# A change to a kernel

A Trainium2 kernel in Tile. Each change is traced through the code before it is run; then its result is given, and at the end why.

## The inputs

From the reference program:

~~~python
D_MODEL = 1024
BATCH = 1
SEQ = 256
DEPTH = 2
GRID_W = 64
CTX_LEN = 256
NORM_EPS = 1e-6
N_BRANCH = 3
D_BRANCH = D_MODEL
D_RNN = D_BRANCH
LRU_BLOCKS = 8
LRU_BLOCK_W = D_RNN // LRU_BLOCKS
LRU_C = 8.0
RNN_CONV = 4
D_HYENA = D_BRANCH
HYENA_ORDER = 2
HYENA_SHORT = 3
HYENA_BANDS = 16
HYENA_EMB = 2 * HYENA_BANDS + 1
HYENA_FFN = 64
HYENA_MIN_DECAY = 3.07
HYENA_MAX_DECAY = 15.35
D_SSM = D_BRANCH
SSM_HEAD_DIM = 64
SSM_HEADS = D_SSM // SSM_HEAD_DIM
SSM_GROUPS = 2
SSM_STATE = 128
SSM_CONV = 4
SSM_CHUNK = 128
D_XBC = D_SSM + 2 * SSM_GROUPS * SSM_STATE
D_FF = -(-8 * D_MODEL // (3 * 256)) * 256
IN_SIZES = (D_RNN, D_RNN, (HYENA_ORDER + 1) * D_HYENA, D_SSM, D_XBC + 2 * SSM_HEADS, N_BRANCH * D_MODEL)
D_IN = sum(IN_SIZES)
kernel_name = 'hybrid_rglru_hyena_ssd_prefix_block'
~~~

The reference program's inputs, by name, type and shape:

~~~text
x: float32 [1, 256, 1024]
c: float32 [1, 1024]
ctx: float32 [1, 256, 1024]
c_ctx: float32 [1024]
w_mod: float32 [2, 1024, 6144]
b_mod: float32 [2, 6144]
norm_mix: float32 [2, 1024]
norm_ffn: float32 [2, 1024]
w_in: float32 [2, 1024, 10784]
rnn_conv_w: float32 [2, 4, 1024]
rnn_conv_b: float32 [2, 1024]
rnn_gate_a_w: float32 [2, 2, 8, 128, 128]
rnn_gate_a_b: float32 [2, 2, 1024]
rnn_gate_x_w: float32 [2, 2, 8, 128, 128]
rnn_gate_x_b: float32 [2, 2, 1024]
rnn_lambda: float32 [2, 2, 1024]
hy_short_w: float32 [2, 3, 3072]
hy_short_b: float32 [2, 3072]
hy_w1: float32 [2, 33, 64]
hy_b1: float32 [2, 64]
hy_w2: float32 [2, 64, 64]
hy_b2: float32 [2, 64]
hy_w3: float32 [2, 64, 4096]
hy_freq: float32 [2, 64]
hy_decay: float32 [2, 4096]
hy_bias: float32 [2, 2, 1024]
ssm_conv_w: float32 [2, 4, 1536]
ssm_conv_b: float32 [2, 1536]
ssm_a_log: float32 [2, 2, 16]
ssm_dt_bias: float32 [2, 2, 16]
ssm_d: float32 [2, 16]
ssm_norm: float32 [2, 1024]
w_branch: float32 [2, 3, 1024, 1024]
w_out: float32 [2, 1024, 1024]
w_up: float32 [2, 1024, 5632]
w_down: float32 [2, 2816, 1024]
final_norm: float32 [1024]
~~~

## The kernel

This version passes the check below. Parts that the changes do not touch are left out, as marked.

~~~python
import math
from contextlib import ExitStack
import numpy as np
import concourse.bass as bass
import concourse.tile as tile
from concourse import mybir
F32 = mybir.dt.float32
F32R = mybir.dt.float32r
AF = mybir.ActivationFunctionType
ALU = mybir.AluOpType
PSUM = bass.MemoryType.PSUM
DRAM = bass.MemoryType.DRAM
P = 128
DEPTH = 2
NEG = -1.0e30
DEBUG = False
SPLIT_LAG = 4
D = 1024
KT = D // P
NTOK = 256
T = 2 * NTOK
GW = 64
GR = NTOK // GW
EPS = 1e-6
NFF = 22
FF_PARTS = ((0, 8), (8, 8), (16, 6))
LRU_C = 8.0
MT_RX, MT_RG, MT_Z, MT_P1, MT_P2, MT_SZ, MT_X, MT_B, MT_C, MT_GT, MT_DT = 0, 8, 16, 24, 32, 40, 48, 56, 58, 60, 84
NMT = 85
COLS = (
    ("norm_mix", KT), ("norm_ffn", KT), ("b_mod", 6 * KT),
    ("rnn_conv_w", 4 * KT), ("rnn_conv_b", KT), ("rnn_gate_a_b", 2 * KT), ("rnn_gate_x_b", 2 * KT),
    ("rnn_lambda", 2 * KT), ("hy_short_w", 3 * 3 * KT), ("hy_short_b", 3 * KT), ("hy_bias", 2 * KT),
    ("ssm_conv_w", 4 * 12), ("ssm_conv_b", 12), ("ssm_norm", KT),
    ("hy_b1", 1), ("hy_b2", 1), ("hy_freq", 1), ("dt_bias", 1),
)
COL_OFF = {}
_o = 0
for _n, _w in COLS:
    COL_OFF[_n] = (_o, _w)
    _o += _w
NCOL = _o
TABLES = {AF.Exp: "exp", AF.Tanh: "exp", AF.Sigmoid: "sigmoid", AF.Sqrt: "sqrt", AF.Gelu_apprx_tanh: "gelu",
          AF.Silu: "silu", AF.Sin: "sin"}
class Flow:
    def __init__(self, blk):
        self.b = blk
        self.tiles = []
        self.pos = self.ndma = self.nsplit = 0
        self.gens = []
        self.res = {}
        self.raw = {}
        self.split = {}
        self.held = set()
    def add(self, key, src, spans, n, kt=KT, need=None):
        self.tiles.append((key, src, spans, n, kt, need))
    def spawn(self, gen):
        self.gens.append([gen, 0])
        return gen
    def mark(self, key, val=True):
        self.res[key] = val
    def prefetch(self):
        b = self.b
        nd, ns = b.ring
        end = len(self.tiles)
        while self.nsplit < min(self.pos + ns, end):
            while self.ndma < min(self.nsplit + nd, end):
                src, kt = self.tiles[self.ndma][1], self.tiles[self.ndma][4]
                st = b.t(b.wp, [P, KT, P], "wst", bufs=nd)
                b.nc.sync.dma_start(out=st[:, 0:kt], in_=src)
                self.raw[self.ndma] = st
                self.ndma += 1
            kt = self.tiles[self.nsplit][4]
            st = self.raw.pop(self.nsplit)
            hi = b.t(b.wp, [P, KT, P], "whi", F32R, bufs=ns)
            lo = b.t(b.wp, [P, KT, P], "wlo", F32R, bufs=ns)
# ... lines 77 to 86 left out
    def gens_step(self):
        for g in list(self.gens):
            w = g[1]
            if isinstance(w, int):
                if w > 1:
                    g[1] = w - 1
                    continue
            elif w not in self.res:
                continue
            while True:
                if not isinstance(w, int):
                    val = self.res[w]
                else:
# ... lines 100 to 108 left out
                g[1] = w
                if isinstance(w, int) or w not in self.res:
                    break
    def busy(self, gens):
        live = [g[0] for g in self.gens]
        return any(g in live for g in gens)
    def drain(self, gens):
        n = 0
        if DEBUG:
            print("drain", self.b.l, self.pos, [(g[0].__name__, g[1]) for g in self.gens])
        while self.busy(gens):
            self.gens_step()
            n += 1
            assert n < 1000, [g[1] for g in self.gens]
        if DEBUG:
            print('   steps', n)
    def tile(self, m=1):
        b = self.b
        self.prefetch()
        todo = [[], []]
        keys = []
        for i in range(self.pos, self.pos + m):
            key, _, spans, n, kt, need = self.tiles[i]
            idle = 0
            while len(self.held) > 2 or (need is not None and need not in self.res):
                self.gens_step()
                idle += 1
                assert idle < 300, ([(g[0].__name__, g[1]) for g in self.gens], self.held)
            if idle and DEBUG:
                print("bubble", b.l, key, idle)
            hi, lo = self.split.pop(i)
            ps = b.t(b.ps_mm, [P, T], "mm")
            keys.append((key, ps))
            for x, (o, e, view, rhi, rlo) in enumerate(spans):
                out = view(ps[:, o:e])
                for k in range(kt):
                    todo[x].append((out, hi, k, rhi, k == 0, False))
                    todo[x].append((out, hi, k, rlo, False, False))
                for k in range(kt):
                    todo[x].append((out, lo, k, rhi, False, k == kt - 1))
        todo = todo[0] + todo[1]
        parts = (3 if n > NTOK else 2) * m
        step = -(-len(todo) // parts)
        for i in range(0, len(todo), step):
            self.gens_step()
            for out, w, k, r, st, sp in todo[i:i + step]:
                b.mm(out, w[:, k], r(k), start=st, stop=sp)
        for key, ps in keys:
            self.res[key] = ps
            self.held.add(key)
        self.pos += m
    def run(self, key):
        while True:
            k = self.tiles[self.pos][0]
            self.tile()
            if k == key:
                return
class Block:
    def __init__(self, tc, a, out, es):
        self.tc = tc
        self.nc = tc.nc
        self.a = a
        self.out = out
        self.es = es
        self.f = Flow(self)
        self.ring = (3, 2)
        self.l = 0
        self.table, self.before, self.group = None, [], []
    def pool(self, name, bufs=1, space=None, es=None):
        es = es or self.es
        if space is None:
            return es.enter_context(self.tc.tile_pool(name=name, bufs=bufs))
        return es.enter_context(self.tc.tile_pool(name=name, bufs=bufs, space=space))
    @staticmethod
    def t(pool, shape, tag, dt=F32, bufs=None):
        return pool.tile(list(shape), dt, tag=tag, name=tag, bufs=bufs)
    def mm(self, out, lhsT, rhs, start=True, stop=True):
        self.nc.tensor.matmul(out=out, lhsT=lhsT, rhs=rhs, start=start, stop=stop)
    def tr(self, out, in_):
        n = in_.shape[0]
        self.nc.tensor.transpose(out, in_, self.ident[0:n, 0:n])
    def act(self, out, in_, func=AF.Identity, bias=None, scale=None):
        kw = {}
        if bias is not None:
            kw["bias"] = bias
        if scale is not None:
            kw["scale"] = scale
        ins = self.nc.scalar.activation(out=out, in_=in_, func=func, **kw).ins
        table = TABLES.get(func)
        if table is None:
            return
        if table != self.table:
            self.table, self.before, self.group = table, self.group, []
        for name in self.group[:1] or self.before:
            self.tc.add_manual_dep(ins, name,
                                   mybir.DependencyInfo(mybir.DependencyClass.NoSync, mybir.DependencyReason.DATA),
                                   reason="activation table order")
        self.group.append(ins.name)
    def tt(self, out, in0, in1, op, eng=None):
        (eng or self.nc.vector).tensor_tensor(out=out, in0=in0, in1=in1, op=op)
    def stt(self, out, in0, scalar, in1, op0, op1):
        self.nc.vector.scalar_tensor_tensor(out=out, in0=in0, scalar=scalar, in1=in1, op0=op0, op1=op1)
    def ts(self, out, in0, s1, op0, s2=None, op1=None):
        if op1 is None:
            self.nc.vector.tensor_scalar(out=out, in0=in0, scalar1=s1, scalar2=None, op0=op0)
        else:
            self.nc.vector.tensor_scalar(out=out, in0=in0, scalar1=s1, scalar2=s2, op0=op0, op1=op1)
    def col(self, name, i=0, n=1, rows=P):
        o, w = COL_OFF[name]
        return self.pp[:rows, o + i:o + i + n]
    def pc(self):
        return self.t(self.ps_c, [P, T], "c")
    def setup(self):
        nc, a, t = self.nc, self.a, self.t
        self.cp = self.pool("cp")
        self.base = self.pool("base")
        self.ps_mm = self.pool("ps_mm", 3, PSUM)
        self.ps_a = self.pool("ps_a", 2, PSUM)
        self.ps_b = self.pool("ps_b", 1, PSUM)
        self.ps_c = self.pool("ps_c", 2, PSUM)
        self.dram = self.pool("dram", 1, DRAM)
        cp = self.cp
        cs = t(cp, [P, 2 * KT], "cs")
# ... lines 232 to 257 left out
    def add_in(self, mt, key, lo=0, perm=False):
# ... lines 259 to 262 left out
        for s, e in spans:
            cm = perm and s >= NTOK
            def pick(name, s=s, e=e, cm=cm):
                def f(k):
                    v = getattr(self, name)[:, k, s:e]
                    return v.rearrange("p (r w) -> p w r", r=GR) if cm else v
                return f
# ... lines 270 to 272 left out
    def add_plain(self, key, src, n, rhi, rlo, kt=KT, need=None, cut=False):
        spans = [(0, n, lambda o: o, rhi, rlo)]
        if cut and n > NTOK:
            spans = [(s, s + NTOK, lambda o: o, lambda k, s=s: rhi(k)[:, s:s + NTOK], lambda k, s=s: rlo(k)[:, s:s + NTOK])
                     for s in range(0, n, NTOK)]
        self.f.add(key, src, spans, n, kt, need)
# ... lines 279 to 281 left out
        def load(i):
            if i < len(todo):
                st = self.t(self.wm, [P, KT * P], "wm", bufs=self.nwm)
                self.wmq.dma_start(out=st, in_=self.a["w_mod"][l, todo[i][0], todo[i][1]])
                sts.append(st)
# ... lines 287 to 312 left out
    def rms_r(self, sq_sum, n, f=1.0, keep=True):
# ... lines 314 to 321 left out
        for b in range(nb):
            self.mm(ps[:, b * P:b * P + P], rc[:, b:b + 1].to_broadcast([P, P]), self.ident)
        if not keep:
            return ps
        r = self.t(self.base, [P, T], "nr")
        self.act(r[:, 0:n], ps[:, 0:n])
        return r
    def sqrt_table(self):
        self.act(self.t(self.base, [P, 1], "dummy"), self.epsc, AF.Sqrt)
    def sq_acc(self, acc, k, xs):
        for s, x in enumerate(xs):
            sl = slice(s * NTOK, s * NTOK + NTOK)
            if k == 0:
                self.act(acc[:, sl], x, AF.Square)
            else:
                sq = self.t(self.base, [P, T], "btmp", bufs=3)
                self.act(sq[:, sl], x, AF.Square)
                self.tt(acc[:, sl], acc[:, sl], sq[:, sl], ALU.add)
    def g_sumsq(self, x, acc):
        yield 6
        for k in range(KT):
            self.sq_acc(acc, k, [x[0][:, k], x[1][:, k]])
            yield 1
# ... lines 345 to 373 left out
    def silu2(self, out, x):
        n = x.shape[-1]
        th = self.t(self.ssd_pool, [P, T], "th")
        self.act(th[:, 0:n], x, AF.Tanh, scale=0.5)
        self.stt(out, th[:, 0:n], 1.0, x, ALU.add, ALU.mult)
    def conv(self, u, ps, w0, wstep, wname, bcol, taps):
        c = lambda k: self.col(wname, w0 + k * wstep)
        self.act(u, ps, AF.Identity, bias=bcol, scale=c(taps[0][0]))
        uv = u.rearrange("p (s n) -> p s n", n=NTOK)
        pv = ps.rearrange("p (s n) -> p s n", n=NTOK)
        for k, sh in taps[1:]:
            if sh < 0:
                o, i = uv[:, :, -sh:], pv[:, :, 0:NTOK + sh]
            else:
                o, i = uv[:, :, 0:NTOK - sh], pv[:, :, sh:]
            self.stt(o, i, c(k), o, ALU.mult, ALU.add)
    TAPS4 = ((2, 0), (1, -1), (0, -2), (3, 1))
    TAPS3 = ((1, 0), (0, -1), (2, 1))
    def ssd_start(self, last):
        nc, a, t, pl = self.nc, self.a, self.t, self.ssd_pool
        self.yc = (2, 3) if last else (0, 1, 2, 3)
        self.y0 = self.yc[0] * P
        self.ny = len(self.yc) * P
        reset = self.rt("u0", 64)
        nc.gpsimd.dma_start(out=reset, in_=a["reset"])
        self.reset = reset
        mst = self.rt("u1", cols=2 * P + 32)
        nc.gpsimd.dma_start(out=mst, in_=a["masksel"])
        maskr = t(pl, [P, 2, P], "maskr", F32R)
        sel = t(pl, [P, 32], "sel", F32R)
        nc.vector.tensor_copy(maskr.rearrange("p a b -> p (a b)"), mst[:, 0:2 * P])
        nc.vector.tensor_copy(sel, mst[:, 2 * P:2 * P + 32])
        self.maskr, self.sel = maskr, sel
        av = t(pl, [P, 64], "av")
        nc.gpsimd.dma_start(out=av, in_=a["a_log"][self.l].partition_broadcast(P))
        self.act(av, av, AF.Exp)
        self.av = av
        dsk = t(pl, [P, 16], "dsk")
        nc.gpsimd.dma_start(out=dsk, in_=a["ssm_d"][self.l].partition_broadcast(P))
        self.dsk = dsk
        nh = t(self.cp, [P, KT], "nh", bufs=2)
        self.ts(nh, self.col("ssm_norm", 0, KT), 0.5, ALU.mult)
        self.nh = nh
        self.btok = t(pl, [P, 2, 4, P], "btok")
        self.cb = t(pl, [P, 2, self.ny], "cb")
        self.yacc = t(self.base, [P, T], "nacc")
        self.ct, self.xt, self.yi, self.zs = {}, {}, {}, {}
        y = [t(self.base, [P, KT, NTOK], "yc")]
        if not last:
            y.append(t(self.base, [P, KT, NTOK], "yl"))
        self.ys = y
    def rt(self, tag, rows=P, cols=T):
        return self.t(self.rg_pool, [P, T], tag)[0:rows, 0:cols]
    def g_dt(self):
        nc, t, pl = self.nc, self.t, self.ssd_pool
# ... lines 429 to 481 left out
        self.dtt, self.stk, self.dec, self.ea, self.nega, self.wst = dtt, stk, dec, ea, nega, wst
        self.f.mark(("dtok", self.l))
    def g_bc(self, g):
        t, pl, y0, ny = self.t, self.ssd_pool, self.y0, self.ny
# ... lines 486 to 505 left out
        self.ct[g] = cc
        self.f.mark(("bcok", self.l, g))
    def g_x(self, j):
        t, pl = self.t, self.ssd_pool
# ... lines 510 to 522 left out
        self.act(self.xt[g][:, :, jj * P:jj * P + P], pt.rearrange("p (c n) -> p c n", c=4), scale=0.5)
        self.f.mark(("xok", self.l, j))
    def g_z(self, j):
        if j > 1:
            yield ("gdone", self.l, j - 2)
        ps = yield ("Z", j)
        zs = self.t(self.ssd_pool, [P, self.ny], "zs", bufs=2)
        self.silu2(zs, ps[:, 0:self.ny])
        self.f.mark(("zok", self.l, j), zs)
    def g_states(self, g):
        nc, t, pl, yc, y0 = self.nc, self.t, self.ssd_pool, self.yc, self.y0
# ... lines 534 to 546 left out
        def weigh(n):
            for d in range(2):
                c = order[d][n]
                x = t(pl, [P, 512], "xw", bufs=2)
                self.tt(hd(x), hd(xt[:, c]), sc(self.wst, c, d), ALU.mult, eng=nc.gpsimd)
                xw[d] = x
# ... lines 553 to 558 left out
        for n in range(4):
            for d in range(2):
                c = order[d][n]
                if n and c in yc:
                    pin = self.pc()
                    self.mm(pin, self.ct[g][:, c * P - y0:c * P - y0 + P], h[d])
# ... lines 565 to 580 left out
            yield 1
        self.f.mark(("yiok", self.l, g))
    def g_heads(self, g):
        t, pl, yc, y0, ny = self.t, self.ssd_pool, self.yc, self.y0, self.ny
        nyc = len(yc)
        yield ("yiok", self.l, g)
        xt, yi = self.xt[g], self.yi[g]
        units = [(jj, e, d) for jj in range(4) for e in range(2) for d in range(2)]
        em, py, xd = {}, {}, {}
        def weigh(jj, d):
            x = t(pl, [P, nyc, P], "xd", bufs=3)
            h = d * 32 + 8 * g + 2 * jj
            self.tt(x.rearrange("p c (h e) -> p c h e", h=2),
                    xt[:, yc[0]:, jj * P:jj * P + P].rearrange("p c (h e) -> p c h e", h=2),
                    self.dtt[:, yc[0]:, h:h + 2].unsqueeze(3).to_broadcast([P, nyc, 2, 64]), ALU.mult,
                    eng=self.nc.gpsimd)
            xd[jj, d] = x
        weigh(0, 0)
        for i in range(len(units) + 2):
            if i >= 2:
                jj, e, d = units[i - 2]
                if e == 0 and d == 0:
                    p = t(self.ps_b, [P, T], "b")
                    py[jj] = p
                    for c in range(nyc):
                        self.mm(p[:, c * P:c * P + P], yi[:, c, jj * P:jj * P + P], self.ident, start=(c == 0), stop=False)
                m = em.pop(i - 2)
                for c in range(nyc):
                    self.mm(py[jj][e * 64:e * 64 + 64, c * P:c * P + P], xd[jj, d][:, c, e * 64:e * 64 + 64],
                            m[:, c * P:c * P + P], start=False, stop=(d == 1 and c == nyc - 1))
                if e == 1 and d == 1:
                    zs = yield ("zok", self.l, 4 * g + jj)
                    self.gate(4 * g + jj, py[jj], zs)
                    self.f.mark(("gdone", self.l, 4 * g + jj))
            if i < len(units):
                jj, e, d = units[i]
                if e == 0 and d == 0:
                    weigh(jj, 1)
                if e == 0 and d == 1 and jj < 3:
                    weigh(jj + 1, 0)
                h = 2 * (4 * g + jj) + e
                hx = d * 32 + h
                pr = t(self.ps_a, [P, T], "a")
                ix = d * 16 + h
                self.mm(pr[:, 0:ny], self.sel[:, ix:ix + 1].to_broadcast([P, P]), self.stk[:, y0:T],
                        start=True, stop=False)
                self.mm(pr[:, 0:ny].rearrange("p (c n) -> p c n", n=P), self.identr,
                        self.maskr[:, d].unsqueeze(1).to_broadcast([P, nyc, P]), start=False, stop=True)
                m = t(pl, [P, ny], "em", bufs=3)
                em[i] = m
                for c in yc:
                    o = c * P - y0
                    self.act(m[:, o:o + P], pr[:, o:o + P], AF.Exp, bias=self.nega[:, c, hx:hx + 1])
            if 1 <= i <= len(units):
                m = em[i - 1]
                self.tt(m, m, self.cb[:, g], ALU.mult)
            yield 1
        self.f.mark(("hdone", self.l, g))
    def gate(self, j, yt, zs):
        ys = []
# ... lines 641 to 650 left out
        if j == KT - 1:
            self.f.mark(("yok", self.l))
    def lru_prep(self):
        t = self.t
# ... lines 655 to 665 left out
    def g_lru(self, last, yout):
        nc, t, pl, l = self.nc, self.t, self.rg_pool, self.l
# ... lines 668 to 670 left out
        for pr in range(KT // 2):
            js = (2 * pr, 2 * pr + 1)
            gws, us = [], []
            for e, j in enumerate(js):
                gw = t(pl, [P, 4, P], f"gw{e}")
                gp.dma_start(out=gw, in_=self.a["gate_w"][l, j])
                gws.append(gw)
            for e, j in enumerate(js):
                ps = yield ("rx", j)
                u = self.rt(f"u{e}")
# ... lines 681 to 683 left out
            rr, ii, aa = [], [], []
            for e, j in enumerate(js):
                r = t(pl, [P, 2, T], f"r{e}")
                i = t(pl, [P, 2, T], f"i{e}")
# ... lines 688 to 690 left out
                        self.mm(ps, gws[e][:, g + d], us[e])
                        self.act(out[:, d], ps, AF.Sigmoid, bias=self.col(name, d * KT + j))
                rr.append(r)
                ii.append(i)
            yield 1
            for e in range(2):
                self.tt(ii[e], ii[e], us[e].unsqueeze(1).to_broadcast([P, 2, T]), ALU.mult, eng=gp)
            for e, j in enumerate(js):
                av = [self.rt(f"w{e}"), None]
                for d in (1, 0):
                    q = d * KT + j
                    if d == 0:
                        av[1] = self.rt(f"u{e}")
                    a = av[1 - d]
                    self.act(a, rr[e][:, d], AF.Exp, scale=self.c8[:, q:q + 1])
                    self.act(rr[e][:, d], rr[e][:, d], AF.Tanh, scale=self.ch[:, q:q + 1])
                    yield 1
                aa.append((av[1], av[0]))
            pgs = []
            for j in js:
                ps = yield ("rg", j)
                pgs.append(ps)
            gls = []
            for e in range(2):
                gl = t(pl, [P, n], "gl", bufs=2)
                self.act(gl, pgs[e][:, 0:n], AF.Gelu_apprx_tanh)
                gls.append(gl)
            for e in range(2):
                self.act(rr[e], rr[e], AF.Sqrt)
            yield 1
            for e, j in enumerate(js):
                r, i = rr[e], ii[e]
                for d in range(2):
                    self.stt(r[:, d], aa[e][d], 1.0, r[:, d], ALU.add, ALU.mult)
                self.tt(i, i, r, ALU.mult)
                yield 1
                h, av = r[:, 0], aa[e][0]
                nc.vector.tensor_tensor_scan(out=h, data0=av, data1=i[:, 0], initial=0.0, op0=ALU.mult, op1=ALU.add)
                h, av = r[:, 1], aa[e][1]
                for s in range(2):
                    sl = slice(s * NTOK, s * NTOK + NTOK)
                    ini = 0.0 if s == 0 else h[:, 0:1]
                    nc.vector.tensor_tensor_scan(out=h[:, sl][:, ::-1], data0=av[:, sl][:, ::-1],
                                                 data1=i[:, 1, sl][:, ::-1], initial=ini, op0=ALU.mult, op1=ALU.add)
                self.tt(r[:, 0, y0:T], r[:, 0, y0:T], r[:, 1, y0:T], ALU.add, eng=gp)
                yield 1
                self.tt(gls[e], gls[e], r[:, 0, y0:T], ALU.mult)
                gp.dma_start(out=yout[j][:, 0:n], in_=gls[e])
    def g_hy_start(self):
        nc, a, t, pl = self.nc, self.a, self.t, self.hy_pool
        inv = t(pl, [P, 4, P], "inv")
        nc.gpsimd.dma_start(out=inv, in_=a["inv"])
        fst = t(pl, [P, 4, P], "t1")
        nc.gpsimd.dma_start(out=fst, in_=a["fwd"])
        fhi = t(pl, [P, 4, P], "fhi", F32R)
        flo = t(pl, [P, 4, P], "flo", F32R)
        self.inv, self.fhi, self.flo = inv, fhi, flo
        self.ks = {}
        for i in range(4):
            self.load_ks(i // 2, i % 2)
        yield 5
        self.act(fhi, fst)
        self.tt(flo, fst, fhi.bitcast(F32), ALU.subtract)
    def sin_rr(self, x, q, outs):
        big = 12582912.0
        self.ts(q, x, 1.0 / (2.0 * math.pi), ALU.mult)
        self.ts(q, q, big, ALU.add)
        self.ts(q, q, big, ALU.subtract)
        for c in (6.28125, 1.93500518798828125e-3, 3.0199159819567529e-7):
            self.stt(x, q, -c, x, ALU.mult, ALU.add)
        lim = 3.1415925
        self.ts(x, x, lim, ALU.min, -lim, ALU.max)
        for o in outs:
            self.act(o, x, AF.Sin)
    def g_filters(self, l, fp, sets):
        nc, a, t = self.nc, self.a, self.t
        col = lambda name: self.pps[l][:64, COL_OFF[name][0]:COL_OFF[name][0] + 1]
        emb = t(fp, [33, NTOK], "emb")
        self.wmq.dma_start(out=emb, in_=a["emb"])
        w1 = t(fp, [33, 64], "w1")
        self.wmq.dma_start(out=w1, in_=a["hy_w1"][l])
        w2 = t(fp, [64, 64], "w2")
        self.wmq.dma_start(out=w2, in_=a["hy_w2"][l])
        kbas = t(fp, [P, 5, P], "kbas")
        nc.gpsimd.dma_start(out=kbas, in_=a["kbas"])
        h2 = t(fp, [P, 2, NTOK], "h2")
        fr = col("hy_freq")
        x, q, h1 = (sets[0][0][i][0:64, 0:NTOK] for i in range(3))
        ps = self.pc()
        self.mm(ps[0:64, 0:NTOK], w1, emb)
        self.ts(x, ps[0:64, 0:NTOK], col("hy_b1"), ALU.add, fr, ALU.mult)
        yield 2
        self.sin_rr(x, q, [h1])
        yield 2
        ps = self.pc()
        self.mm(ps[0:64, 0:NTOK], w2, h1)
        self.ts(x, ps[0:64, 0:NTOK], col("hy_b2"), ALU.add, fr, ALU.mult)
        nc.vector.memset(h2, 0.0)
        yield 2
        self.sin_rr(x, q, [h2[0:64, 0], h2[64:128, 1]])
        yield 2
        def work(i):
            for jp in range(i, KT // 2, len(sets)):
                if i:
                    yield 1
                yield from self.filt(l, jp, fp, kbas, h2, *sets[i])
        self.fgens = [self.f.spawn(work(i)) for i in range(len(sets))]
    def slots(self):
        w = [self.t(self.base, [P, KT, T], tag) for tag in ("hhi", "hlo")]
        return [w[i // KT][:, i % KT] for i in range(11)], w[1][:, 3:KT], self.ps_c, "c"
    def filt(self, l, jp, fp, kbas, h2, sl, ks, pool, ptag):
        nc, t = self.nc, self.t
        gp = nc.gpsimd
        pc = lambda: t(pool, [P, T], ptag)
        hv = {(ti, d): sl[2 * ti + d] for ti in range(2) for d in range(2)}
        acc, s0, dcs = sl[4], sl[5], sl[6:8]
        dcy, w3 = sl[8:10], sl[10]
        q = gp
        q.dma_start(out=w3, in_=self.a["hy_w3"][l, jp])
        for d in range(2):
            q.dma_start(out=dcy[d], in_=self.a["hy_decay"][l, jp, d * 512:d * 512 + 512].partition_broadcast(P))
        yield 2
        for n, (d, ti) in enumerate(((0, 0), (0, 1), (1, 0), (1, 1))):
            dc = dcs[n % 2]
            self.act(dc, dcy[d], AF.Exp, scale=self.tneg[:, ti:ti + 1])
            ps = pc()
            self.mm(ps, h2[:, d, ti * P:ti * P + P], w3)
            h = hv[ti, d]
            if ti == 0:
                self.stt(h, ps, self.maska, dc, ALU.mult, ALU.mult)
            else:
                self.tt(h, ps, dc, ALU.mult)
            yield 1
            if n == 0:
                self.act(acc, h, AF.Abs)
            else:
                self.act(dc, h, AF.Abs)
                self.tt(acc, acc, dc, ALU.add)
        a0, a1, b0, b1 = hv[0, 0], hv[0, 1], hv[1, 0], hv[1, 1]
        s1, d0, d1 = dcs[0], dcs[1], b0
        self.tt(s0, a0, a1, ALU.add)
        self.tt(d0, a0, a1, ALU.subtract, eng=gp)
        self.tt(s1, b0, b1, ALU.add)
        self.tt(d1, b0, b1, ALU.subtract, eng=gp)
        yield 1
        pt = pc()
        for b in range(4):
            self.mm(pt[:, b:b + 1], acc[:, b * P:b * P + P], self.ones[:, 0:1])
            self.mm(pt[:, 4 + b:5 + b], w3[:, b * P:b * P + P], h2[:, 0, 0:1])
        kc = self.kcol[l][:, jp]
        inv, cb, k0 = kc[:, 0:4], kc[:, 4:8], kc[:, 8:12]
        self.act(k0, pt[:, 4:8])
        self.act(inv, pt[:, 4:8], AF.Abs)
        self.tt(inv, inv, pt[:, 0:4], ALU.add)
        nc.vector.reciprocal(out=inv, in_=inv)
        self.tt(cb, inv, k0, ALU.mult)
        o, _ = COL_OFF["hy_bias"]
        hb = self.pps[l][:, o:o + 2 * KT].rearrange("p (o j) -> p o j", o=2)[:, :, 2 * jp:2 * jp + 2]
        self.tt(cb.rearrange("p (o j) -> p o j", o=2), cb.rearrange("p (o j) -> p o j", o=2), hb, ALU.add)
        sp, sm, dm, dp = a0, s0, a1, b0
        self.tt(sp, s0, s1, ALU.add)
        self.tt(sm, s0, s1, ALU.subtract)
        self.tt(dm, d0, d1, ALU.subtract, eng=gp)
        self.tt(dp, d0, d1, ALU.add, eng=gp)
        yield 2
        for n, src in enumerate((sp, sm, sp, dm, dp)):
            ps = pc()
            self.mm(ps, kbas[:, n], src)
            self.act(ks[:, n], ps)
            yield 1
        q.dma_start(out=self.kd[l, jp], in_=ks)
    def load_ks(self, jp, o):
        k = self.t(self.hy_pool, [P, 5, 256], f"ks{o}", bufs=2)
        self.nc.gpsimd.dma_start(out=k, in_=self.kd[self.l, jp][:, :, o * 256:o * 256 + 256])
        self.ks[jp, o] = k
    def g_part(self, u, n, js, w):
        t, pl = self.t, self.hy_pool
        m = None
        if u > 1:
            yield ("udone", self.l, u - 2)
        for e, j in enumerate(js):
            ps = yield ("hy", n, j)
            if m is None:
                m = t(pl, [P, 2, NTOK], f"hp{n}", bufs=2)
            ci = n * KT + j
            self.conv(m.rearrange("p s n -> p (s n)")[:, e * w:e * w + w], ps[:, 0:w], ci, 3 * KT, "hy_short_w",
                      self.col("hy_short_b", ci), self.TAPS3)
        self.f.mark(("part", self.l, u, n), m)
    def g_unit(self, u, js, un, jp, yout, last):
        nc, t, pl = self.nc, self.t, self.hy_pool
        rev = slice(NTOK - 1, P - 1, -1)
        w = NTOK if last else T
        for n in range(3):
            self.f.spawn(self.g_part(u, n, js, w))
        if u:
            yield ("udone", self.l, u - 1)
        z = yield ("part", self.l, u, 0)
        spans = [(slice(0, 2), un)] if not last else [(slice(0, 1), 0), (slice(1, 2), 1)]
        for o in range(2):
            sd = t(pl, [P, 2, 2, P], "sd")
            self.tt(sd[:, 0], z[:, :, 0:P], z[:, :, rev], ALU.add)
            self.tt(sd[:, 1], z[:, :, 0:P], z[:, :, rev], ALU.subtract)
            yield 2
            pt = self.pc()
            for b in range(4):
                self.tr(pt[:, b * P:b * P + P], sd[:, b // 2, b % 2])
            th = t(pl, [P, 2, 2 * P], "th", F32R)
            tl = t(pl, [P, 2, 2 * P], "tl", F32R)
            self.act(th.rearrange("p a b -> p (a b)"), pt)
            self.tt(tl.rearrange("p a b -> p (a b)"), pt, th.rearrange("p a b -> p (a b)").bitcast(F32), ALU.subtract)
            yield 2
            fc = t(self.ps_a, [P, 2, 256], "a")
            fs = t(self.ps_a, [P, 2, 256], "a")
            for f, grp, b, src in ((fc, 0, 0, 0), (fc, 1, 1, 1), (fs, 0, 2, 1), (fs, 1, 3, 0)):
                self.mm(f[:, grp], self.fhi[:, b], th[:, src], start=True, stop=False)
                self.mm(f[:, grp], self.fhi[:, b], tl[:, src], start=False, stop=False)
                self.mm(f[:, grp], self.flo[:, b], th[:, src], start=False, stop=True)
            ks = self.ks[jp, o]
            def kv(sl):
                if last:
                    return ks[:, sl]
                return ks[:, sl, un * P:un * P + P].unsqueeze(2).to_broadcast([P, 2, 2, P])
            def fv(f):
                return f if last else f.rearrange("p g (s c) -> p g s c", s=2)
            kr, kq, ki = kv(slice(0, 2)), kv(slice(2, 0, -1)), kv(slice(3, 5))
            pp = t(pl, [P, 2, 256], "pp")
            qq = t(pl, [P, 2, 256], "qq")
            t1 = t(pl, [P, 2, 256], "t1")
            self.tt(fv(pp), fv(fc), kr, ALU.mult)
            self.tt(fv(t1), fv(fs), ki, ALU.mult)
            self.tt(pp, pp, t1, ALU.add)
            yield 1
            t2 = t(pl, [P, 2, 256], "t1")
            self.tt(fv(qq), fv(fs), kq, ALU.mult)
            self.tt(fv(t2), fv(fc), ki, ALU.mult)
            self.tt(qq, qq, t2, ALU.subtract)
            if (last or un == 1) and jp + 2 < KT // 2:
                self.load_ks(jp + 2, o)
            p = yield ("part", self.l, u, o + 1)
            yield 2
            uv = t(self.ps_b, [P, 2, 2, P], "b")
            for s in range(2):
                c = slice(s * P, s * P + P)
                self.mm(uv[:, 0, s], pp[:, 0, c], self.inv[:, 0], start=True, stop=False)
                self.mm(uv[:, 0, s], qq[:, 1, c], self.inv[:, 3], start=False, stop=True)
                self.mm(uv[:, 1, s], pp[:, 1, c], self.inv[:, 1], start=True, stop=False)
                self.mm(uv[:, 1, s], qq[:, 0, c], self.inv[:, 2], start=False, stop=True)
            inv, cb = self.kcol[self.l][:, jp, 0:4], self.kcol[self.l][:, jp, 4:8]
            vs = t(pl, [P, 2, P], "vs")
            g = t(pl, [P, 2, NTOK], "t1")
            for sp, ti in spans:
                iv, cv = inv[:, o * 2 + ti:o * 2 + ti + 1], cb[:, o * 2 + ti:o * 2 + ti + 1]
                self.act(vs[:, sp], uv[:, 1, sp], AF.Identity, scale=iv)
                self.stt(g[:, sp, 0:P], z[:, sp, 0:P], cv, vs[:, sp], ALU.mult, ALU.add)
                self.stt(g[:, sp, rev], z[:, sp, rev], cv, vs[:, sp], ALU.mult, ALU.subtract)
                self.stt(g[:, sp, 0:P], uv[:, 0, sp], iv, g[:, sp, 0:P], ALU.mult, ALU.add)
                self.stt(g[:, sp, rev], uv[:, 0, sp], iv, g[:, sp, rev], ALU.mult, ALU.add)
            self.tt(p, p, g, ALU.mult)
            z = p
        self.f.mark(("udone", self.l, u))
        if last:
            for e, j in enumerate(js):
                nc.gpsimd.dma_start(out=yout[j][:, 0:NTOK], in_=z[:, e])
        else:
            nc.gpsimd.dma_start(out=yout[js[0]], in_=z.rearrange("p s n -> p (s n)"))
    def g_split(self, b, yd, n):
        t = self.t
        def tiles():
            bufs = 1 if n > NTOK else 2
            self.sb[b] = tuple(t(self.sp_pool, [P, KT, n], tag, F32R, bufs=bufs) for tag in ("shi", "slo"))
            return self.sb[b]
        if b == 2:
            shi, slo = tiles()
            yield ("yok", self.l)
            yield SPLIT_LAG
            r = self.rms_r(self.yacc, n, 0.25)
            yield 1
            for j in range(KT):
                for s in range(n // NTOK):
                    sl = slice(s * NTOK, s * NTOK + NTOK)
                    y = self.ys[s][:, j]
                    self.stt(y, y, self.nh[:, j:j + 1], r[:, sl], ALU.mult, ALU.mult)
                    self.act(shi[:, j, sl], y)
                    self.tt(slo[:, j, sl], y, shi[:, j, sl].bitcast(F32), ALU.subtract)
                yield 1
            self.m = [t(self.base, [P, KT, NTOK], "yc")]
            if n > NTOK:
                self.m.append(t(self.base, [P, KT, NTOK], "yl"))
        else:
            ys = []
            def load(j):
                y = t(self.sp_pool, [P, n], "yld", bufs=3)
                self.nc.gpsimd.dma_start(out=y, in_=yd[j][:, 0:n])
                ys.append(y)
            if b:
                yield ("split", self.l, 0)
            for j in range(3):
                load(j)
            yield ("splitgo", self.l, b)
            yield 10 if n <= NTOK and not b else 1
            shi, slo = tiles()
            for j in range(KT):
                self.act(shi[:, j], ys[j])
                self.tt(slo[:, j], ys[j], shi[:, j].bitcast(F32), ALU.subtract)
                if j + 3 < KT:
                    load(j + 3)
                if j % 2:
                    yield 1
        self.f.mark(("split", self.l, b))
    def g_branch(self, b, n):
        t = self.t
        gs = {}
        def gates():
            for j in range(KT):
                ps = yield ("gt", b, j)
                gs[j] = t(self.base, [P, T], "btmp", bufs=3)[:, 0:n]
                self.act(gs[j], ps[:, 0:n], AF.Tanh, scale=0.5)
        self.gate_gen = self.f.spawn(gates())
        for j in range(KT):
            ps = yield ("wb", b, j)
            g = gs[j]
            if b == 2:
                for s, m in enumerate(self.m):
                    sl = slice(s * NTOK, s * NTOK + NTOK)
                    self.stt(m[:, j], g[:, sl], 1.0, ps[:, sl], ALU.add, ALU.mult)
            else:
                self.stt(g[:, 0:n], g[:, 0:n], 1.0, ps[:, 0:n], ALU.add, ALU.mult)
                for s, m in enumerate(self.m):
                    sl = slice(s * NTOK, s * NTOK + NTOK)
                    self.tt(m[:, j], m[:, j], g[:, sl], ALU.add)
            if b == 1:
                self.split_m(j)
    def split_m(self, j):
        a = self.t(self.v_pool, [P, T], "vh", F32R, bufs=11)
        b = self.t(self.v_pool, [P, T], "vl", F32R, bufs=11)
        for s, m in enumerate(self.m):
            sl = slice(s * NTOK, s * NTOK + NTOK)
            self.act(a[:, sl], m[:, j], scale=0.5)
            self.stt(b[:, sl], m[:, j], 0.5, a[:, sl].bitcast(F32), ALU.mult, ALU.subtract)
        self.mh.append(a)
        self.ml.append(b)
    def g_out(self, xprev, xnew, mi, acc):
        for j in range(KT):
            xp = xprev(j)
            if j == 4 and len(xnew) == 1:
                self.sqrt_table()
            ps = yield ("wo", j)
            for s, x in enumerate(xnew):
                sl = slice(s * NTOK, s * NTOK + NTOK)
                self.stt(x[:, j], ps[:, sl], self.modt[:, 2, j, mi[s]:mi[s] + 1], xp[s], ALU.mult, ALU.add)
            self.sq_acc(acc, j, [x[:, j] for x in xnew])
    def g_up(self, n):
        t = self.t
        for f in range(NFF):
            pg = yield ("ug", f)
            sg = t(self.base, [P, T], "btmp", bufs=3)
            self.act(sg[:, 0:n], pg[:, 0:n], AF.Silu)
            pu = yield ("uu", f)
            self.tt(sg[:, 0:n], pu[:, 0:n], sg[:, 0:n], ALU.mult)
            a = t(self.v_pool, [P, T], "vh", F32R, bufs=11)
            b = t(self.v_pool, [P, T], "vl", F32R, bufs=11)
            self.act(a[:, 0:n], sg[:, 0:n])
            self.tt(b[:, 0:n], sg[:, 0:n], a[:, 0:n].bitcast(F32), ALU.subtract)
            self.vh[f], self.vl[f] = a, b
    def g_down(self, x, mi, acc):
        for i, (k0, nk) in enumerate(FF_PARTS):
            for j in range(KT):
                if i == len(FF_PARTS) - 1 and j == 2:
                    self.sqrt_table()
                ps = yield ("dn", i, j)
                for s, xx in enumerate(x):
                    sl = slice(s * NTOK, s * NTOK + NTOK)
                    self.stt(xx[:, j], ps[:, sl], self.modt[:, 5, j, mi[s]:mi[s] + 1], xx[:, j], ALU.mult, ALU.add)
                if i == len(FF_PARTS) - 1:
                    self.sq_acc(acc, j, [xx[:, j] for xx in x])
    def plan(self, last):
        f, a, l = self.f, self.a, self.l
        y0 = NTOK if last else 0
        n = T - y0
        X = lambda j: self.add_in(MT_X + j, ("X", j), perm=True)
        Z = lambda j: self.add_in(MT_SZ + j, ("Z", j), lo=y0)
        H = lambda i, j: self.add_in(MT_Z + 8 * i + j, ("hy", i, j), lo=y0)
        RX = lambda j: self.add_in(MT_RX + j, ("rx", j))
        RG = lambda j: self.add_in(MT_RG + j, ("rg", j), lo=y0)
        GT = lambda b, j: self.add_in(MT_GT + b * KT + j, ("gt", b, j), lo=y0)
        WB = lambda b, j: self.add_plain(("wb", b, j), a["w_branch"][l, b, j], n, lambda k: self.sb[b][0][:, k],
                                         lambda k: self.sb[b][1][:, k], need=("split", l, b))
        self.add_in(MT_DT, ("dt",), perm=True)
        for g in range(2):
            self.add_in(MT_B + g, ("B", g), perm=True)
            self.add_in(MT_C + g, ("C", g), lo=y0, perm=True)
        for j in range(4):
            X(j)
        for i in range(0, KT, 2):
            RX(i), RX(i + 1)
            if i < 4:
                X(4 + i), X(5 + i)
            Z(i), Z(i + 1)
            RG(i), RG(i + 1)
        GT(2, 0), GT(2, 1)
        def s_branch(j):
            WB(2, j)
            if j + 2 < KT:
                GT(2, j + 2)
        def sr_branch():
            for j in range(KT):
                s_branch(j)
                yield
            GT(0, 0)
            for j in range(KT):
                if j + 1 < KT:
                    GT(0, j + 1)
                WB(0, j)
                yield
        if last:
            sb = sr_branch()
            for u in range(4):
                for i in range(3):
                    H(i, 2 * u), H(i, 2 * u + 1)
                    for j in range((1, 1, 2)[i]):
                        next(sb)
        else:
            H(0, 0), H(1, 0), H(2, 0)
            for j in range(1, KT):
                H(0, j), H(1, j), s_branch(j - 1), H(2, j)
            s_branch(KT - 1)
        for b in (1,) if last else (0, 1):
            GT(b, 0)
            for j in range(KT):
                if j + 1 < KT:
                    GT(b, j + 1)
                WB(b, j)
        for j in range(KT):
            self.add_plain(("wo", j), a["w_out"][l, j], n, lambda k: self.mh[k][:, 0:n], lambda k: self.ml[k][:, 0:n])
        def up(i):
            for w, s in ((0, "ug"), (1, "uu")):
                self.add_plain((s, i), a["w_up"][l, w, i], n, lambda k: self.fhi2[:, k, 0:n], lambda k: self.flo2[:, k, 0:n], cut=i == 0)
        nup = 0
        for i, (k0, nk) in enumerate(FF_PARTS):
            while nup < min(k0 + nk + 1, NFF):
                up(nup)
                nup += 1
            for j in range(KT):
                self.add_plain(("dn", i, j), a["w_down"][l, j][:, k0:k0 + nk], n,
                               lambda k, k0=k0: self.vh[k0 + k][:, 0:n], lambda k, k0=k0: self.vl[k0 + k][:, 0:n], nk)
    def run(self):
        nc, t, f = self.nc, self.t, self.f
        self.setup()
        x = [t(self.base, [P, KT, NTOK], "yc"), t(self.base, [P, KT, NTOK], "yl")]
        yr = [t(self.dram, [P, T], f"yr{j}") for j in range(KT)]
        yh = [t(self.dram, [P, T], f"yh{j}") for j in range(KT)]
        self.kd = {(l, jp): t(self.dram, [P, 5, T], f"kd{l}{jp}") for l in range(DEPTH) for jp in range(KT // 2)}
        self.kcol = [t(self.cp, [P, KT // 2, 12], f"kcol{l}") for l in range(DEPTH)]
        acc = t(self.base, [P, T], "nacc")
        for l in range(DEPTH):
            self.l = l
            last = l == DEPTH - 1
            self.pp, self.modt = self.pps[l], self.modts[l]
            f.res.clear()
            self.plan(last)
            y0 = NTOK if last else 0
            n = T - y0
            mi = (1,) if last else (0, 1)
            with ExitStack() as ls:
                self.ring = (4, 3) if last else (4, 2)
                self.wp = self.pool(f"wp{l}", es=ls)
                st = ExitStack()
                if l == 0:
                    self.wm = self.pool("wm0", es=st)
                    self.nwm, self.wmq, self.modstep = 9, nc.sync, 1
                    fp = self.pool("fl0", es=st)
                    sets = []
                    for i in range(2):
                        w = t(fp, [P, 2 * KT, T], f"w{i}")
                        sets.append(([w[:, k] for k in range(11)], w[:, 11:]) + ((self.ps_a, "a"), (self.ps_c, "c"))[i])
                    f.spawn(self.g_filters(0, fp, sets))
                    f.gens_step()
                    g = f.spawn(self.mods(0, (1, 0)))
                    f.gens_step()
                    for s in range(2):
                        nc.sync.dma_start(out=x[s], in_=self.a["x"][s])
                    sq = f.spawn(self.g_sumsq(x, acc))
                    f.drain([g, sq])
                f.prefetch()
                hhi = t(self.base, [P, KT, T], "hhi", F32R)
                hlo = t(self.base, [P, KT, T], "hlo", F32R)
                self.hhi, self.hlo = hhi, hlo
                f.spawn(self.g_norm(x, (0, 1), acc, 0, "norm_mix", hhi, hlo))
                f.drain([g[0] for g in f.gens])
                f.drain(self.fgens)
                st.close()
                self.sb, self.mh, self.ml, self.vh, self.vl = {}, [], [], {}, {}
                with self.tc.tile_pool(name=f"ssd{l}", bufs=1) as self.ssd_pool, \
                        self.tc.tile_pool(name=f"rg{l}", bufs=1) as self.rg_pool:
                    self.ssd_start(last)
                    self.lru_prep()
                    f.spawn(self.g_dt())
                    for g in range(2):
                        f.spawn(self.g_bc(g))
                    for j in range(KT):
                        f.spawn(self.g_x(j))
                    for j in range(KT):
                        f.spawn(self.g_z(j))
                    for g in range(2):
                        f.spawn(self.g_states(g))
                        f.spawn(self.g_heads(g))
                    f.spawn(self.g_lru(last, yr))
                    br = f.spawn(self.g_branch(2, n))
                    f.tile(2)
                    f.run(("gt", 2, 1))
                    f.drain([g[0] for g in f.gens if g[0] not in (br, self.gate_gen)])
                self.sp_pool = self.pool(f"sp{l}", es=ls)
                with self.tc.tile_pool(name=f"hy{l}", bufs=1) as self.hy_pool:
                    f.spawn(self.g_split(2, None, n))
                    f.spawn(self.g_hy_start())
                    sr = f.spawn(self.g_split(0, yr, n))
                    units = [[2 * u, 2 * u + 1] for u in range(4)] if last else [[j] for j in range(KT)]
                    for u, js in enumerate(units):
                        f.spawn(self.g_unit(u, js, 0 if last else js[0] % 2, js[0] // 2, yh, last))
                    if last:
                        f.mark(("splitgo", l, 0))
                    f.run(("wb", 2, 7))
                    if last:
                        f.spawn(self.g_branch(0, n))
                        f.run(("wb", 0, 7))
                    f.drain([g[0] for g in f.gens if g[0] is not sr])
                self.v_pool = self.pool(f"v{l}", es=ls)
                self.wm = self.v_pool
                self.nwm, self.wmq, self.modstep = 3, nc.gpsimd, 2
                md = None
                if not last:
                    md = f.spawn(self.mods(0, (2, 3, 4, 5)))
                if not last:
                    f.mark(("splitgo", l, 0))
                else:
                    f.mark(("splitgo", l, 1))
                f.spawn(self.g_split(1, yh, n))
                for b in (1,) if last else (0, 1):
                    f.spawn(self.g_branch(b, n))
                    f.run(("wb", b, 7))
                    if not last and b == 0:
                        f.mark(("splitgo", l, 1))
                f.drain([g[0] for g in f.gens if g[0] is not md])
                def xprev(j):
                    if last:
                        return [x[1][:, j]]
                    b = t(self.sp_pool, [P, n], "yld", bufs=3)
                    for s in range(2):
                        nc.gpsimd.dma_start(out=b[:, s * NTOK:s * NTOK + NTOK], in_=self.a["x"][s, :, j])
                    return [b[:, 0:NTOK], b[:, NTOK:T]]
                if last:
                    xn = [x[1]]
                else:
                    xn = [t(self.base, [P, KT, NTOK], "yc"), t(self.base, [P, KT, NTOK], "yl")]
                acc = t(self.base, [P, T], "nacc")
                go = f.spawn(self.g_out(xprev, xn, mi, acc))
                if not last:
                    f.spawn(self.g_filters(1, self.pool("fl1", es=ls), [self.slots()]))
                f.run(("wo", 7))
                f.drain([go])
                bufs = 1 if n > NTOK else 2
                h2h = t(self.sp_pool, [P, KT, n], "shi", F32R, bufs=bufs)
                h2l = t(self.sp_pool, [P, KT, n], "slo", F32R, bufs=bufs)
                self.fhi2, self.flo2 = h2h, h2l
                g = f.spawn(self.g_norm(xn, mi, acc, 3, "norm_ffn", h2h, h2l))
                f.drain([g])
                acc = t(self.base, [P, T], "nacc")
                f.spawn(self.g_up(n))
                f.spawn(self.g_down(xn, mi, acc))
                if not last:
                    self.modstep = 4
                    f.spawn(self.mods(1, (1, 0, 2, 3, 4, 5)))
                if not last:
                    f.tile(2)
                f.run(("dn", 2, 7))
                f.drain([g[0] for g in f.gens])
            x = xn
# ... lines 1268 to 1274 left out
def build(tc, a, out):
    with ExitStack() as es:
        Block(tc, a, out, es).run()
def _consts():
    i = np.arange(P)
# ... lines 1280 to 1328 left out
    def chan(v):
        v = v.reshape(-1, v.shape[-1] // P, P)
        return v.reshape(-1, P).T
    def tiles(w):
        k, m = w.shape
        return np.ascontiguousarray(w.reshape(k // P, P, m // P, P).transpose(2, 1, 0, 3))
    def row_col(v):
        c = np.zeros((P, 1), np.float32)
        c[:v.shape[0], 0] = v
        return c
# ... lines 1339 to 1383 left out
def kernel(**inputs):
    import concourse.bacc as _bacc
    from concourse.bass_utils import run_bass_kernel_spmd as _run
    arrays = layout(inputs)
    nc = _bacc.Bacc("TRN2", target_bir_lowering=False, num_devices=1)
    a = {k: nc.dram_tensor(f"in_{k}", v.shape, F32, kind="ExternalInput").ap() for k, v in arrays.items()}
    out = nc.dram_tensor("out", (KT, P, NTOK), F32, kind="ExternalOutput").ap()
    with tile.TileContext(nc) as tc:
        build(tc, a, out)
    r = _run(nc, [{f"in_{k}": v for k, v in arrays.items()}], core_ids=[0])
    o = r.results[0]["out"]
    return np.ascontiguousarray(o.reshape(D, NTOK).T).reshape(1, NTOK, D)
~~~

## The check

Each version is built for the chip and then run in the instruction-level simulator with its race detector on. The run must end, and the outputs must be finite and agree with the reference within bounds. A version can fail by a data race, a semaphore race, a deadlock, NaN or inf, wrong values, a read of memory that it has not written, or a refusal by the build. The simulator fills memory that was never written with NaN and refuses most reads of bytes that still belong to an earlier tile. Tile gives a tile its slot at its first write; tiles of one tag take their slots in the order in which the code first writes them, while other ready work may be reordered; a deadlock over slots is found when the kernel is built. The race detector takes semaphore waits and drains, with what follows from them, as order. Queue order serves between TensorE's matmuls and transposes, except in the row-tile case below; on another engine it does not order a compute instruction's write after an earlier compute instruction's read, whatever the distance. It also counts as data races, when nothing orders them, two engines on one PSUM bank and 32-partition quadrant, reads included; two matmuls from different row tiles of one tiling mode into one bank and quadrant; and two Pool instructions in which different Q7 cores both read or both write the same 16 partitions, the cores being counted from each operand's start partition. A wait on an engine's compute instruction covers its earlier compute instructions. Most reads of SBUF or PSUM bytes last written under another tensor's name are refused, padding included.

## Change 1, to the kernel above

~~~diff
--- before.py
+++ after.py
@@ -10,6 +10,7 @@
 ALU = mybir.AluOpType
 PSUM = bass.MemoryType.PSUM
 DRAM = bass.MemoryType.DRAM
+HX = {2: 0, 4: 1, 6: 2}
 P = 128
 DEPTH = 2
 NEG = -1.0e30
@@ -864,7 +865,7 @@
         self.nc.gpsimd.dma_start(out=k, in_=self.kd[self.l, jp][:, :, o * 256:o * 256 + 256])
         self.ks[jp, o] = k
     def g_part(self, u, n, js, w):
-        t, pl = self.t, self.hy_pool
+        t, pl = self.t, self.hp_pool
         m = None
         if u > 1:
             yield ("udone", self.l, u - 2)
@@ -876,12 +877,15 @@
             self.conv(m.rearrange("p s n -> p (s n)")[:, e * w:e * w + w], ps[:, 0:w], ci, 3 * KT, "hy_short_w",
                       self.col("hy_short_b", ci), self.TAPS3)
         self.f.mark(("part", self.l, u, n), m)
+    def spawn_parts(self, u, js, w):
+        for n in range(3):
+            self.f.spawn(self.g_part(u, n, js, w))
     def g_unit(self, u, js, un, jp, yout, last):
         nc, t, pl = self.nc, self.t, self.hy_pool
         rev = slice(NTOK - 1, P - 1, -1)
         w = NTOK if last else T
-        for n in range(3):
-            self.f.spawn(self.g_part(u, n, js, w))
+        if u or not last:
+            self.spawn_parts(u, js, w)
         if u:
             yield ("udone", self.l, u - 1)
         z = yield ("part", self.l, u, 0)
@@ -1087,6 +1091,8 @@
                 X(4 + i), X(5 + i)
             Z(i), Z(i + 1)
             RG(i), RG(i + 1)
+            if last and i in HX:
+                H(HX[i], 0), H(HX[i], 1)
         GT(2, 0), GT(2, 1)
         def s_branch(j):
             WB(2, j)
@@ -1106,7 +1112,8 @@
             sb = sr_branch()
             for u in range(4):
                 for i in range(3):
-                    H(i, 2 * u), H(i, 2 * u + 1)
+                    if u:
+                        H(i, 2 * u), H(i, 2 * u + 1)
                     for j in range((1, 1, 2)[i]):
                         next(sb)
         else:
@@ -1180,6 +1187,8 @@
                 f.drain(self.fgens)
                 st.close()
                 self.sb, self.mh, self.ml, self.vh, self.vl = {}, [], [], {}, {}
+                if last:
+                    self.hp_pool = self.pool("hp", es=ls)
                 with self.tc.tile_pool(name=f"ssd{l}", bufs=1) as self.ssd_pool, \
                         self.tc.tile_pool(name=f"rg{l}", bufs=1) as self.rg_pool:
                     self.ssd_start(last)
@@ -1196,11 +1205,15 @@
                         f.spawn(self.g_heads(g))
                     f.spawn(self.g_lru(last, yr))
                     br = f.spawn(self.g_branch(2, n))
+                    if last:
+                        self.spawn_parts(0, (0, 1), n)
                     f.tile(2)
                     f.run(("gt", 2, 1))
                     f.drain([g[0] for g in f.gens if g[0] not in (br, self.gate_gen)])
                 self.sp_pool = self.pool(f"sp{l}", es=ls)
                 with self.tc.tile_pool(name=f"hy{l}", bufs=1) as self.hy_pool:
+                    if not last:
+                        self.hp_pool = self.hy_pool
                     f.spawn(self.g_split(2, None, n))
                     f.spawn(self.g_hy_start())
                     sr = f.spawn(self.g_split(0, yr, n))
~~~

### Trace

1. The diff, hunk by hunk.
   - `HX = {2: 0, 4: 1, 6: 2}` maps a loop index in `plan` to a hyena part number.
   - `g_part` takes its `hp0..hp2` tiles (`[P, 2, NTOK]` F32, 2 KiB, `bufs=2`) from `self.hp_pool`.
   - `spawn_parts` is the old three-trip spawn loop. `g_unit` calls it only `if u or not last`.
   - `plan`, last layer: `H(HX[i], 0), H(HX[i], 1)` follow the `RG` pair at i = 2, 4, 6. The later list emits `H` only `if u`.
   - `run`, last layer: a pool "hp" opens on `ls` before the ssd and rg pools, and `spawn_parts(0, (0, 1), n)` comes before `f.tile(2)`. For layer 0, `hp_pool` is `hy_pool`.

2. Tile list of the last layer. The loop runs i = 0, 2, 4, 6. i=0 adds no H, i=2 adds H(0,0), H(0,1), i=4 adds H(1,0), H(1,1), and i=6 adds H(2,0), H(2,1). The later loop skips u=0 and keeps u=1..3. Each of the 24 H tiles therefore appears exactly once. With u=0 the four `next(sb)` calls still run, so the first tile after ("gt",2,1) is WB(2,0).

3. Do the early H tiles have consumers, or does `len(self.held) > 2` stall? `self.spawn_parts(0, (0, 1), n)` comes before `f.tile(2)`, and each `g_part` yields `("hy", n, 0)` and then `("hy", n, 1)`. With u=0 the test `if u > 1` is skipped. The consumers exist before the first H tile, so this closes.

4. Shape. The w passed is n = 256, and `ps[:, 0:w]` is the half that `add_in` with lo=y0 produces. `conv` gives a view with s=1, and the two e values write columns 0:256 and 256:512 of m. Both halves are written before `self.f.mark(("part", self.l, u, n), m)`. The operands and engines are the same as for units 1 to 3.

5. Slots of hp. Unit 0 takes one slot of each tag and unit 1 the second. Unit 2 waits for `("udone", self.l, u - 2)`. At u=1 the parts are spawned by `g_unit` before its own wait on `udone` 0. Order per tag is u=0, 1, 2, 3, so no slot cycle arises here.

6. Space. hp adds 3 × 2 × 2 KiB = 12 KiB under ssd and rg in layer 1, and later under sp and v. In the sp and v phase layer 1 has wp 40, hp 12, sp 35 and v 44, together 131 KiB. Layer 0 has wp 32, sp 38, v with wm 56 and fl1 about 6, together about 132 KiB. In the ssd phase the layer-1 tiles are smaller (cb, zs, xd, em, gl and yi have half the columns), which offsets most of the 20 KiB by which wp and hp exceed layer 0. The total cannot be formed, because g_dt, g_bc, g_x, g_states and setup are partly left out.

7. What is live on entry to the hy phase of layer 1? `f.drain([g[0] for g in f.gens if g[0] not in (br, self.gate_gen)])` includes the three part generators. They have ended, so ("part",1,0,0), ("part",1,0,1) and ("part",1,0,2) are all in `self.res`. `f.res.clear()` runs only at the start of a layer.

8. Spawn order in the hy phase is g_split(2), g_hy_start, g_split(0), then g_unit 0 to 3. No step runs until `f.run(("wb", 2, 7))`. Its first tile is WB(2,0) with `need=("split", l, b)`, and split 2 is not marked yet. So `tile` loops on `self.gens_step()` before it emits a matmul, for as long as split 2 takes: `yield SPLIT_LAG` (4), 1, and eight yields of 1. That is about 14 trips, below the assert at 300.

9. Step arithmetic of `gens_step`. The printed head is `if w > 1: g[1] = w - 1; continue`, and at w of 0 or 1 the generator runs. A `yield 5` made at step 1 counts 5, 4, 3, 2 over steps 2 to 5 and resumes at step 6. A `yield 2` at step s resumes at step s+2. A yielded key already in `self.res` does not break, per `if isinstance(w, int) or w not in self.res: break`, so that generator goes on in the same step. Some lines between are left out, but these rules are printed.

10. Question: does g_unit 0 now reach `self.fhi` before g_hy_start writes it?
    - Step 1: g_hy_start allocates `fhi`, `flo`, sets the attributes, issues the ks loads, and stops at `yield 5`. Later in the same step g_unit 0 skips the spawn and the `udone` wait. It asks for ("part",1,0,0), finds it, emits both `sd` writes, and stops at `yield 2`.
    - Step 3: four transposes into `pt`, then `th` and `tl` are written, then `yield 2`.
    - Step 5: `self.mm(f[:, grp], self.fhi[:, b], th[:, src], start=True, stop=False)` is emitted, with `self.flo` in the third matmul.
    - Step 6: g_hy_start resumes with `self.act(fhi, fst)` and `self.tt(flo, fst, fhi.bitcast(F32), ALU.subtract)`.
    The twelve matmuls on `fhi` and `flo` come one step before the only writes of those tiles.

11. Could something hold g_unit 0 back by a step? Its waits up to the matmuls are the part key, already in res, and the two `yield 2`. `self.pc()` and the `ps_a` tiles involve no generator wait. Nothing holds it.

12. How did the passing code keep the order? H(0,0) and H(0,1) were the first tiles of this phase, each with parts = 2 `gens_step` calls. Part 0 was marked around step 5, so the matmuls on `fhi` came near step 9, after step 6. The hoist removes that delay while `yield 5` stays.

13. What does the machine do? Dependencies follow the order of tracing, so the later ACT write is at best a write after the matmul's read, and nothing puts it before. `fhi` and `flo` are fresh tiles of the new `hy1` pool. The bytes under them are unwritten or belong to earlier sp, ssd or rg tiles under other names. No write under the names fhi or flo precedes the read.

14. A second effect at the same place: `t1` has one slot, held by `fst`. At step 5 g_unit 0 asks for another `t1` and writes it before the code's read of `fst` at step 6. The later read can still be scheduled first, since it does not depend on the new `t1`. A cycle is possible but does not follow from the printed lines. `inv` is safe, because its DMA is emitted at step 1. `ks` is loaded at step 1 as well.

15. Layer 0 is untouched in this respect: `not last` still spawns the parts in `g_unit`, and `hp_pool = self.hy_pool` is set before the first step.

16. Weighing. The read of `fhi` and `flo` in layer 1 before any write of them follows from fixed generator counts, on every schedule. It comes ahead of the possible `t1` slot cycle and the uncountable space in step 6. The forecast is a refused read of memory not yet written, at the first DFT matmuls of unit 0 in the last layer.

Verdict before the run: it reads memory that it has not written, or goes out of bounds (chance of passing: 5 in 100).

### Result

The version read memory that it had not written, or went out of bounds.

~~~text
RuntimeError: Attempt to read data for sbuf tensor fhi_13543 (id: 1707) accessed memory that's potentially conflicting with
  - yi_12419 (line 185, 
~~~

## Trying a fix

Step 10 found it: unit 0's matmuls are emitted at step 5, before g_hy_start writes fhi and flo at step 6. The refused tensor is fhi_13543 (id 1707); its bytes still belong to yi_12419, whose entry is cut after "line 185". A key marked after both writes supplies the order.

~~~diff
--- before.py
+++ after.py
@@ -753,4 +753,5 @@
         self.act(fhi, fst)
         self.tt(flo, fst, fhi.bitcast(F32), ALU.subtract)
+        self.f.mark(("dftok", self.l))
     def sin_rr(self, x, q, outs):
         big = 12582912.0
@@ -904,4 +905,5 @@
             self.tt(tl.rearrange("p a b -> p (a b)"), pt, th.rearrange("p a b -> p (a b)").bitcast(F32), ALU.subtract)
             yield 2
+            yield ("dftok", self.l)
             fc = t(self.ps_a, [P, 2, 256], "a")
             fs = t(self.ps_a, [P, 2, 256], "a")
~~~

Unit 0 of the last layer now stops at step 5 and goes on in step 6, after g_hy_start, which stands earlier in the generator list. Both DFT tiles are then written, and fst is read before the next t1 is taken. Later units find the key set. The wait adds no tile and no cycle, since g_hy_start waits only on a count. What remains is a later fault in the hoisted parts that the early stop hid. Chance of passing: 88 in 100.

The patched version passed the check.

The run confirms that the read is no longer refused and that no later fault shows in the simulator; the patched version was not run on a chip. The patch cures the fault: both writes are traced before the matmuls. It keeps the whole change and gives up one generator step of unit 0 in the last layer. The wait could also stand ahead of the `sd` writes, at the cost of holding those back too.

## Why change 1 failed

The deciding rule is Tile's, and the order it acts on comes from the code: Tile derives dependencies from traced order, so a write traced later is ordered after the read at best. Before the change, unit 0 had to wait for `H(0, 0), H(0, 1)` to be computed in this phase, and that wait with its two `yield 2` outlasted `yield 5`. A chip would multiply by another tile's bytes and be harmed too; not run.

The trace in hindsight. The forecast before the run was right. Step 10 decided it, and steps 7 and 9 carry it. Step 12's "came near step 9" is one step short. `g_part` 0 marks at step 5, but it was appended behind `g_unit` 0, which therefore resumes at step 6; two `yield 2` put the matmuls at step 10, still after step 6. That recount leans on `gens_step` and `add_in`, partly left out. Step 6 formed no ssd-phase total; the run got as far as an addressed `fhi`, and the patched version passes with the same pools, so the space suffices. The `t1` cycle of step 14 did not come first, and the patched version removes that order too, since unit 0 asks for `t1` only after `dftok`, behind the traced read of `fst`.

To carry over. When work is hoisted so that a generator's key is already marked at spawn, count the remaining fixed yields against every tile another generator writes after its own fixed yield. Where a wait that was only a by-product of the moved work kept an order that is still needed, make that order again, by a mark of its own or by tracing the writes earlier.
